# A change to a kernel

A Trainium2 kernel in Tile. Each change is traced through the code before it is run; then its result is given, and at the end why.

## The inputs

From the reference program:

~~~python
D_MODEL = 1024
BATCH = 1
SEQ = 256
DEPTH = 2
GRID_W = 64
CTX_LEN = 256
N_MIXERS = 2
HEAD_DIM = 64
N_HEADS = D_MODEL // HEAD_DIM
DECAY_LORA = 64
AAA_LORA = 64
GATE_LORA = 128
CONV_W = 3
N_EXPERTS = 16
N_GROUPS = 4
EXPERTS_PER_GROUP = N_EXPERTS // N_GROUPS
TOP_K = 2
EXPERT_DIM = 512
N_RWKV = (DEPTH + N_MIXERS - 1) // N_MIXERS
N_SCONV = DEPTH // N_MIXERS
RMS_EPS = 1e-6
GN_EPS = 64e-5
L2_EPS = 1e-12
kernel_name = 'hybrid_rwkv7_shortconv_grouped_moe_prefix_dit'
_drawn_inputs = setup_inputs
def setup_inputs(seed: int = 0) -> dict:
    key = jax.random.key(seed)
    ks = iter(jax.random.split(key, 48))
    def nrm(shape, scale):
        return scale * jax.random.normal(next(ks), shape, jnp.float32)
    def uni(shape, lo, hi):
        return jax.random.uniform(next(ks), shape, jnp.float32, lo, hi)
    d, na, nb = D_MODEL, N_RWKV, N_SCONV
    inv = d ** -0.5
    return {
        'x': nrm((BATCH, SEQ, d), 1.0),
        'c': nrm((BATCH, d), 1.0),
        'ctx': nrm((BATCH, CTX_LEN, d), 1.0),
        'c_ctx': nrm((d,), 1.0),
        'ada_w': nrm((DEPTH, d, 6 * d), 0.5 * inv),
        'ada_b': nrm((DEPTH, 6 * d), 0.01),
        'norm_g': 1.0 + nrm((DEPTH, 2, d), 0.02),
        'rw_mu': uni((na, 6, d), 0.0, 1.0),
        'rw_w_rkv': nrm((na, 3, d, d), inv),
        'rw_w0': uni((na, 2, d), -6.0, -1.0),
        'rw_w1': nrm((na, 2, d, DECAY_LORA), inv),
        'rw_w2': nrm((na, 2, DECAY_LORA, d), 0.1 * DECAY_LORA ** -0.5),
        'rw_a0': nrm((na, 2, d), 0.1),
        'rw_a1': nrm((na, 2, d, AAA_LORA), inv),
        'rw_a2': nrm((na, 2, AAA_LORA, d), 0.5 * AAA_LORA ** -0.5),
        'rw_g1': nrm((na, d, GATE_LORA), inv),
        'rw_g2': nrm((na, GATE_LORA, d), GATE_LORA ** -0.5),
        'rw_k_k': 0.85 + nrm((na, d), 0.05),
        'rw_k_a': 1.0 + nrm((na, d), 0.05),
        'rw_r_k': nrm((na, N_HEADS, HEAD_DIM), 0.1),
        'rw_gn_w': 1.0 + nrm((na, d), 0.02),
        'rw_gn_b': nrm((na, d), 0.01),
        'rw_w_o': nrm((na, d, d), inv),
        'sc_w_in': nrm((nb, d, 3 * d), inv),
        'sc_conv': nrm((nb, CONV_W, d), CONV_W ** -0.5),
        'sc_w_out': nrm((nb, d, d), inv),
        'router_w': nrm((d, N_EXPERTS), inv),
        'router_b': nrm((N_EXPERTS,), 0.01),
        'moe_w_gate': nrm((DEPTH, N_EXPERTS, d, EXPERT_DIM), inv),
        'moe_w_up': nrm((DEPTH, N_EXPERTS, d, EXPERT_DIM), inv),
        'moe_w_down': nrm((DEPTH, N_EXPERTS, EXPERT_DIM, d), EXPERT_DIM ** -0.5),
        'final_g': 1.0 + nrm((d,), 0.02),
    }
def setup_inputs(seed=0):
    import zlib
    import numpy as np
    out = dict(_drawn_inputs(seed))
    spreads = {}
    factors = {'rw_w1': 8.0,
     'rw_w2': 4.591,
     'rw_r_k': 3.033,
     'rw_gn_w': 11.347,
     'rw_gn_b': 40.907,
     'final_g': 23.84}
    for name, (base, spread) in spreads.items():
        noise = np.random.default_rng([zlib.crc32(name.encode()), seed]).standard_normal(out[name].shape)
        drawn = base * np.exp(spread * noise) if base else spread * noise
        out[name] = __import__('jax').numpy.asarray(drawn.astype(out[name].dtype))
    for name, factor in factors.items():
        out[name] = (out[name] * factor).astype(out[name].dtype)
    return out
~~~

## The kernel

This version passes the check below. Parts that the changes do not touch are left out, as marked.

~~~python
import itertools
from contextlib import ExitStack
import numpy as np
import concourse.bass as bass
import concourse.tile as tile
from concourse import mybir
F32 = mybir.dt.float32
F32R = mybir.dt.float32r
AF = mybir.ActivationFunctionType
ALU = mybir.AluOpType
AX = mybir.AxisListType
PSUM = bass.MemoryType.PSUM
DRAM = bass.MemoryType.DRAM
D = 1024
T = 256
TC = 256
TT = T + TC
P = 128
NB = D // P
CH = 64
NCH = TT // CH
E = 16
FE = 512
EPS_RMS = 1e-6
EPS_GN = 64e-5
EPS_L2 = 1e-24
SPLIT = 22
LATE = 1
ADA1 = (1, 1, 1, 1, 1, 1, 1, 1)
ADA2 = (1, 1, 0, 1, 0, 0, 1, 1)
# ... lines 31 to 37 stand in the diff
NRING = 9
L2E = (2,)
VB = 0
IFE = 16
EK = 3
FP = (0, 1)
IDD = 0
CI = 1
CN = 2
W2 = 4
WL = 2
WV = 2
SQ = 0
# ... lines 51 to 55 left out
WSB = 3
# ... lines 57 to 69 left out
OE = 0
OL = 0
CDEC = float(np.exp(-0.5))
_VN = [("c", 8), ("c_ctx", 8), ("ada_b", 96), ("norm_g", 32), ("mu", 48), ("w0", 16), ("a0", 16),
       ("k_k", 8), ("k_a", 8), ("r_k", 8), ("gn_w", 8), ("gn_b", 8), ("conv", 24), ("final_g", 8),
       ("rb", 16)]
VO = {}
NV = 0
for _n, _w in _VN:
# ... lines 79 to 85 stand in the diff
for _n, _w in _CN:
    CO[_n] = NC
    NC += _w
def _constants():
    c = np.zeros((P, NC), np.float32)
    p = np.arange(P)
    r = p % 64
    def put(name, a):
        a = np.broadcast_to(np.asarray(a, np.float32).reshape(a.shape[0], -1), (P, dict(_CN)[name]))
        c[:, CO[name]:CO[name] + a.shape[1]] = a
    s = np.arange(64)
    one = np.ones((P, 64))
    put("ident", np.eye(P))
    put("i2", r[:, None] == s[None])
    put("maskb", np.stack([s[None] < r[:, None], s[None] > 63 - r[:, None]], 1))
    put("unit", np.stack([p % 32 < 16, p % 32 >= 16], 1))
    put("maskg", np.stack([np.concatenate([one, r[:, None] <= s[None]], 1),
                           np.concatenate([one, 63 - r[:, None] >= s[None]], 1)], 1))
    put("maskh", r[:, None] >= s[None])
    put("hsel", np.stack([p < 64, p >= 64], 1))
    put("sel", np.stack([p % 32 == 0, p % 32 == 1], 1))
    put("one2", np.ones((P, 2)))
    put("ones", np.ones((P, P)))
    put("tri", p[:, None] < p[None])
# ... lines 110 to 115 stand in the diff
    def __init__(self, tc, nc, io):
        self.tc, self.nc, self.io = tc, nc, io
    def split(self, hi, lo, src):
        self.nc.scalar.copy(hi, src)
        self.nc.vector.tensor_sub(lo, src, hi.bitcast(F32))
    def mm3(self, out, lhs, rhs, start, stop):
        mm = self.nc.tensor.matmul
        mm(out, lhs[0], rhs[0], start=start, stop=False)
        mm(out, lhs[0], rhs[1], start=False, stop=False)
# ... lines 125 to 127 left out
    def k(self, name, a=0, b=None):
        w = dict(_CN)[name]
        t, o = (self.cst, 0) if CO[name] < NC1 else (self.cst2, NC1)
        return t[:, CO[name] - o + a:CO[name] - o + (w if b is None else b)]
    def wpiece(self, src, into=None):
        if into is not None:
            self.nc.sync.dma_start(into, src)
            return into
        nb, ne = self.nring, self.nextra
        self.nw += 1
        ring = self.ring if self.nw % (nb + ne) < nb else self.extra
        t = ring.tile([P, 2048], F32, tag="w", name="w")
        self.nc.sync.dma_start(t, src)
        return t
    def extra_ring(self, es, n, name):
        self.extra = es.enter_context(self.tc.tile_pool(name=name, bufs=n))
# ... lines 144 to 147 left out
    def ada(self, l, cg, into=None, ps=None, ws=None):
        nc = self.nc
        if ws is None:
            ws = [self.wpiece(self.io["ada"][l, cg][:, 2048 * hf:2048 * hf + 2048], into and into[hf])
                  for hf in range(2)]
        yield
        if ps is None:
            ps = self.ps_ada.tile([P, 512], F32, tag="ada", name="adaps")[:, :P]
        for kc in range(NB):
            w = ws[kc // 4][:, 512 * (kc % 4):512 * (kc % 4) + 512]
            for j in range(4):
                nc.tensor.matmul(ps[32 * j:32 * j + 32, :], self.sc[:, 2 * kc:2 * kc + 32], w[:, P * j:P * j + P],
                                 start=kc == 0, stop=kc == NB - 1)
        yield
        t = self.small.tile([P, 4, 32], F32, tag="adat", name="adat")
        nc.vector.transpose(out=t.rearrange("p q n -> p (q n)"), in_=ps)
        nc.vector.tensor_add(self.mod[l][:, cg * 4:cg * 4 + 4, :], t[:, :, 0:2],
                             self.v("ada_b", l * 48 + cg * 4, 4).unsqueeze(2).broadcast_to([P, 4, 2]))
    def adas(self, n):
        for _ in range(n):
            if self.todo:
                for _ in self.ada(*self.todo.pop(0)):
                    pass
                yield
    def rms_spread(self, ps, nt, pool, psum):
        nc = self.nc
        rs = pool.tile([P, 8], F32, tag="rsm", name="rs")[:, :2 * nt]
        nc.scalar.activation(rs, ps[:, :2 * nt], AF.Sqrt, bias=self.eps_rms, scale=1.0 / D)
        nc.vector.reciprocal(rs, rs)
        pb = psum.tile([P, 512], F32, tag="proj", name="rmspb")[:, :nt * P]
        for t in range(nt):
            nc.tensor.transpose(pb[:, t * P:t * P + P], rs[:, 2 * t:2 * t + 1].broadcast_to([P, P]), self.k("ident"))
        return pb
    def mod_cols(self, l, base, gi, which, name):
        nc = self.nc
        a = self.keep.tile([P, NB], F32, name=f"moda{name}")
        nc.vector.scalar_tensor_tensor(a, self.mod[l][:, base + 8:base + 16, which], 1.0,
                                       self.v("norm_g", gi * 8, 8), op0=ALU.add, op1=ALU.mult)
        return a, self.mod[l][:, base:base + 8, which]
    def setup(self, es):
        tc, nc, io = self.tc, self.nc, self.io
        self.nw, self.nextra, self.nring = 0, 0, 2
        self.keep = es.enter_context(tc.tile_pool(name="keep", bufs=1))
        self.ring = es.enter_context(tc.tile_pool(name="ring", bufs=2))
# ... lines 192 to 194 left out
        nc.scalar.dma_start(self.vec, io["vec"])
        self.cst = keep.tile([P, NC1], F32, name="cst")
        nc.scalar.dma_start(self.cst, io["cst"][:, :NC1])
# ... lines 198 to 204 left out
        nc.scalar.activation(self.sc[:, 0:2 * NB:2], self.v("c", 0, 8), AF.Silu)
        nc.scalar.activation(self.sc[:, 1:2 * NB:2], self.v("c_ctx", 0, 8), AF.Silu)
    def rwkv_proj(self, right):
        tc, nc, io = self.tc, self.nc, self.io
# ... lines 209 to 211 left out
        psr = right.enter_context(tc.tile_pool(name="p1pr", bufs=2, side="right", space=PSUM))
        with ExitStack() as es:
# ... lines 214 to 216 left out
            psl = es.enter_context(tc.tile_pool(name="p1ps", bufs=2, space=PSUM))
            self.extra_ring(es, 2, "p1ring")
            ps2 = es.enter_context(tc.tile_pool(name="p1n", bufs=2, space=PSUM))
            ps = Turns(psr, psl)
# ... lines 221 to 247 left out
                nc.tensor.matmul(pr[:, 2 * t:2 * t + 2], sq[2][:, t * P:t * P + P], self.k("one2"),
                                 start=True, stop=True)
# ... lines 250 to 291 left out
            def modulate(fb):
                f = slice(fb, fb + 1)
                with behind(gate if GM else []):
                    nc.vector.scalar_tensor_tensor(xx[:, fb, :], xx[:, fb, :], 0.5, xn[:, fb, :],
                                                   op0=ALU.mult, op1=ALU.subtract)
                    for (lo, hi, w), a, b in zip(rows, (ac, al), (bc, bl)):
                        nc.scalar.activation(xn[:, fb, lo:hi], xn[:, fb, lo:hi], AF.Identity, bias=b[:, f],
                                             scale=a[:, f])
# ... lines 300 to 349 left out
            def parts(w, first):
                wh, wl = [t.rearrange("p (f k m) -> p f k m", f=2, k=NB) for t in w]
                return [(first + f, wh[:, f], wl[:, f]) for f in range(2)]
            def proj_fm(x, wi, n, done, steps, begun=()):
                def piece(i):
# ... lines 355 to 383 left out
                    nc.tensor.transpose(ss[:, t * P:t * P + P], sq[:, t * P:t * P + P], self.k("ident"))
# ... lines 385 to 511 left out
    def rwkv_wkv(self, project_v, right, h, outer):
        tc, nc, io = self.tc, self.nc, self.io
        with ExitStack() as es:
            kw = dict(reuse_waits="tile")
            early = es.enter_context(ExitStack())
            two = early.enter_context(tc.tile_pool(name="p2two", bufs=2, **kw))
            el = early.enter_context(tc.tile_pool(name="p2el", bufs=1, **kw))
            st = early.enter_context(tc.tile_pool(name="p2st", bufs=1, **kw))
            pp = self.ps_ada
            pq_ = es.enter_context(tc.tile_pool(name="p2pq", bufs=4, space=PSUM, **kw))
# ... lines 522 to 588 left out
            def first(q, d):
# ... lines 590 to 596 left out
                ws = el.tile([P, TT], F32, tag="ws", name="ws")
                nc.scalar.activation(ws, wp, AF.Tanh, bias=wah[:, 8 * d + fb:8 * d + fb + 1], scale=0.5)
                at = el.tile([P, TT], F32, tag="at", name="at", bufs=2)
# ... lines 600 to 651 left out
                bt = el.tile([P, 4, P], F32, tag="ws", name="bt")
# ... lines 653 to 672 left out
                        nc.tensor.transpose(pat[:, j], al_bd[:, 4 * g + j], self.k("ident"))
# ... lines 674 to 678 left out
                            nc.tensor.transpose(pq[:, j], bt[:, j], self.k("ident"))
# ... lines 680 to 761 left out
            def chain(q):
                q.yt = yt = two2.tile([P, 2, P], F32, tag="yt", name="yt", bufs=1)
                po = [[None] * NCH for _ in range(2)]
                def where(i, d):
                    return i // 4, (3 - i % 4 if d else i % 4)
# ... lines 767 to 793 left out
                    nc.tensor.matmul(pbn[:, 2 * a:2 * a + 2], q.kdsum[:, a * P:a * P + P], self.k("hsel"),
                                     start=True, stop=True)
# ... lines 796 to 814 left out
                    nc.tensor.transpose(pyt[:, a * P:a * P + P], q.yt[:, a, :], self.k("ident"))
# ... lines 816 to 839 left out
            def urgent(gen, n):
                done = object()
# ... lines 842 to 859 left out
            pc = es.enter_context(tc.tile_pool(name="p2pc", bufs=2, space=PSUM, **kw))
# ... lines 861 to 863 left out
            nxt = load(1)
# ... lines 865 to 877 left out
            for fb in range(NB):
# ... lines 879 to 888 left out
                prev, cur, nxt = cur, nxt, nn
# ... lines 890 to 893 left out
            self.ws = es.enter_context(tc.tile_pool(name="wows", bufs=WSB))
            ro.begin()
            yh, yl = [t.rearrange("p t f -> p (t f)").rearrange("p (f t) -> p f t", t=T) for t in ro.h2t]
            acc = [pq_.tile([P, 2, T], F32, tag="q", name="oacc") for _ in range(4)]
# ... lines 898 to 919 left out
    def sources(self):
        io = self.io
# ... lines 922 to 939 left out
    def pump(self):
        while len(self.coming) + self.held < self.nring + self.nextra:
            src = next(self.src, None)
# ... lines 943 to 949 left out
    def done(self, n):
        self.held -= n
        self.pump()
# ... lines 953 to 975 left out
        pt = self.ps.tile([P, 512], F32, tag="m", name="fillps")
# ... lines 977 to 987 left out
    def dense(self, act, n, done, first=1, before=None, last=False):
        fo = 0
        while fo < NB:
            k = 1 if fo else first
            ws = [self.wnext(NB, NB - 1 - fo - i if last else AHEAD) for i in range(k)]
# ... lines 993 to 1005 left out
    def square(self, pool, h, fb, acc, dve=True):
# ... lines 1007 to 1012 left out
    def inv_rms(self, pool, acc, last, touch=None):
# ... lines 1014 to 1017 left out
                nc.tensor.matmul(pr[:, 2 * t:2 * t + 2], sq[:, t * P:t * P + P], self.k("one2"),
                                 start=i == 0, stop=i == 2)
# ... lines 1020 to 1029 left out
    def touch(self, func, after, scale=1.0):
        self.nc.scalar.activation(self.small.tile([P, 1], F32, tag="touch", name="touch"), after[:, 0:1], func,
                                  scale=scale)
# ... lines 1033 to 1042 left out
    def open_post(self, es):
        tc, nc, io = self.tc, self.nc, self.io
        post = es.enter_context(tc.tile_pool(name="post", bufs=1))
        self.extra_ring(es, NRING, "moring")
        self.src, self.loaded, self.ready, self.nsplit = self.sources(), [], [], 0
        self.coming, self.held, self.nused = [], 0, 0
# ... lines 1049 to 1053 left out
    def run(self, stop=None):
        tc, nc, io = self.tc, self.nc, self.io
        with ExitStack() as es:
# ... lines 1057 to 1063 left out
            with ExitStack() as e2:
                mid = e2.enter_context(tc.tile_pool(name="mid", bufs=1, side="right"))
                self.tw, self.ta = [[mid.tile([P, TT], F32R, name=f"{n}{d}") for d in range(2)] for n in ("tw", "ta")]
                self.sg = mid.tile([P, T], F32, name="sg")
                self.ps_ada = e2.enter_context(tc.tile_pool(name="psada", bufs=2, space=PSUM))
# ... lines 1069 to 1074 left out
            self.ps = es.enter_context(tc.tile_pool(name="ps", bufs=2, space=PSUM))
            self.moe(0, h, ro, lambda step: self.conv(h, step))
            self.moe(1, h, self.ro, lambda step: self.final(h, step))
    def final(self, h, step):
        tc, nc = self.tc, self.nc
        with self.tc.tile_pool(name="fin", bufs=2) as pool:
            hn = pool.tile([P, NB, T], F32, name="hn", bufs=1)
            acc = pool.tile([P, 4, T], F32, name="acc2", bufs=1)
# ... lines 1083 to 1095 left out
                        nc.tensor.matmul(pr[:, 2 * t:2 * t + 2], acc[:, a, t * P:t * P + P], self.k("one2"),
                                         start=a + t == 0, stop=a == 3, skip_group_check=True)
# ... lines 1098 to 1110 left out
    def conv(self, h, step):
        tc, nc, io = self.tc, self.nc, self.io
        n = T + 2
        with ExitStack() as es:
            narrow, self.ps = self.ps, Turns(self.ps, es.enter_context(tc.tile_pool(name="cvps", bufs=2, space=PSUM)))
            self.fill(*FILL[1])
            self.ro = ro = Routing(self, 1, h, self.ps, "m")
            self.ws = es.enter_context(tc.tile_pool(name="cvws", bufs=WSB))
            pool = es.enter_context(tc.tile_pool(name="cv", bufs=2))
            one = es.enter_context(tc.tile_pool(name="cv1", bufs=1))
# ... lines 1121 to 1124 left out
            acc = one.tile([P, 2, T], F32, name="acc1")
# ... lines 1126 to 1138 left out
            for fb in range(NB):
                last = self.square(pool, h, fb, acc, SQ & 1)
# ... lines 1141 to 1157 left out
            def b_done(fo, pt):
# ... lines 1159 to 1161 left out
                nc.scalar.activation(c, u[:, fo], AF.Copy, scale=self.v("conv", 8 + fo))
                c3 = c.rearrange("p (r w) -> p r w", w=64)
                u3 = u[:, fo].rearrange("p (r w) -> p r w", w=64)
                nc.vector.scalar_tensor_tensor(c3[:, :, 1:], u3[:, :, :63], self.v("conv", fo), c3[:, :, 1:],
                                               op0=ALU.mult, op1=ALU.add)
                nc.vector.scalar_tensor_tensor(c3[:, :, :63], u3[:, :, 1:], self.v("conv", 16 + fo), c3[:, :, :63],
                                               op0=ALU.mult, op1=ALU.add)
                nc.vector.scalar_tensor_tensor(c, t, cb, c, op0=ALU.add, op1=ALU.mult)
                self.split(oh[:, fo], ol[:, fo], c)
            self.pool_share = 3
            self.dense((xh, xl), n, c_done, first=2, before=norm)
# ... lines 1173 to 1178 left out
            self.dense((oh, ol), T, o_done, last=True)
            self.pool_share = 1 << 30
            ro.block(NB - 1)
            self.ps = narrow
    def first_max(self, oh, val, m, idx):
        nc = self.nc
        b = list(val.shape)
        nc.vector.tensor_reduce(m, val, axis=AX.X, op=ALU.max)
        nc.vector.tensor_tensor(out=oh, in0=val, in1=m.unsqueeze(2).broadcast_to(b), op=ALU.is_equal)
        nc.vector.tensor_mul(oh, oh, idx)
        return b
    def first_of(self, oh, first, idx):
        nc = self.nc
        nc.vector.tensor_reduce(first, oh, axis=AX.X, op=ALU.max)
        nc.vector.tensor_tensor(out=oh, in0=idx, in1=first.unsqueeze(2).broadcast_to(list(idx.shape)), op=ALU.is_equal)
    def route(self, ro, pool):
# ... lines 1195 to 1199 left out
        for t in range(2):
            nc.vector.scalar_tensor_tensor(s3[:, t], ro.raw[:, t], ro.rs[:, 2 * t:2 * t + 1], ro.shift,
                                           op0=ALU.mult, op1=ALU.add)
        nc.scalar.activation(s, s, AF.Sigmoid)
        self.touch(AF.Silu, s)
        ro.tokens()
        sel = tl(32, "r_sel")
        nc.vector.tensor_add(sel.rearrange("p (t e) -> p t e", t=2), s3,
                             self.v("rb", 0, 16).unsqueeze(1).broadcast_to([P, 2, 16]))
        def four(t):
            return t.rearrange("p (g e) -> p g e", e=4)
        lidx = four(self.k("lidx"))
        o1, o2 = tl(32, "r_o1"), tl(32, "r_o2")
        m1, m2, mi, gs, gm, gf = [tl(8, n) for n in ("r_m1", "r_m2", "r_mi", "r_gs", "r_gm", "r_gf")]
        self.first_max(four(o1), four(sel), m1, lidx)
        self.first_of(four(o1), mi, lidx)
        nc.vector.scalar_tensor_tensor(sel, o1, -3e30, sel, op0=ALU.mult, op1=ALU.add)
        self.first_max(four(o2), four(sel), m2, lidx)
# ... lines 1218 to 1220 left out
        gidx = self.k("gidx").rearrange("p (t g) -> p t g", t=2)
        self.first_max(h3, g3, gm[:, 0:2], gidx)
        self.first_of(h3, gf[:, 0:2], gidx)
        self.first_of(four(o2), mi, lidx)
        nc.vector.tensor_add(o1, o1, o2)
        nc.vector.tensor_mul(four(o1), four(o1), gh.unsqueeze(2).broadcast_to([P, 8, 4]))
        pk = self.ps.tile([P, 512], F32, tag="m", name="pk")
        nc.tensor.matmul(pk[:, 0:32], self.k("tri"), o1, start=True, stop=False, skip_group_check=True)
        nc.tensor.matmul(pk[:, 16:32], self.k("ones"), o1[:, 0:16], start=False, stop=True, skip_group_check=True)
        rank = tl(32, "r_rank")
        nc.vector.scalar_tensor_tensor(rank, pk[:, 0:32], 1.0, o1, op0=ALU.add, op1=ALU.mult)
        nc.vector.tensor_scalar_add(rank, rank, -1.0)
        return s, o1, rank
    def weights(self, pool, s, o):
# ... lines 1235 to 1238 left out
        c3 = cmb.rearrange("p (t e) -> p t e", t=2)
        nc.vector.tensor_reduce(den, c3, axis=AX.X, op=ALU.add)
        nc.vector.reciprocal(den, den)
        nc.vector.tensor_mul(c3, c3, den.unsqueeze(2).broadcast_to([P, 2, 16]))
        return cmb
    def counts(self, pool, o):
        nc = self.nc
        pk = self.ps.tile([P, 512], F32, tag="m", name="pc")
        for t in range(2):
# ... lines 1248 to 1254 stand in the diff
        return ci
    def moe(self, l, h, ro, then):
        tc, nc, io = self.tc, self.nc, self.io
        with ExitStack() as outer:
            psa = outer.enter_context(tc.tile_pool(name="mopa", bufs=1, space=PSUM))
            es = outer.enter_context(ExitStack())
            one, h2t = ro.one, ro.h2t
            es.push(ro.outer)
            psy = es.enter_context(tc.tile_pool(name="mopy", bufs=2, space=PSUM))
            ps = self.ps
            am, bm = ro.a, ro.b
            ro.norm(one)
            self.fill(*FILL[2 * l])
            s, o, rank = self.route(ro, one)
            self.filled()
            ro.close()
# ... lines 1271 to 1277 stand in the diff
                    rk = pool.tile([P, 32], F32, tag="rk", name="rk", bufs=1)
                    nc.vector.tensor_scalar_add(rk, rank, -float(off))
# ... lines 1280 to 1286 stand in the diff
                for t in range(2):
                    nc.tensor.transpose(pt[:, t * P:t * P + P], g[:, t, j].bitcast(F32), self.k("ident"))
                for t in range(2):
                    nc.tensor.matmul(pt[:, T:T + 1], g[:, t, j].bitcast(F32), cmb[:, t * E + e:t * E + e + 1],
# ... lines 1291 to 1298 stand in the diff
                    for f in range(step):
# ... lines 1300 to 1310 stand in the diff
                        else:
                            nc.scalar.activation(xe[:, fb], src, AF.Identity, bias=bm[:, fb:fb + 1],
                                                 scale=am[:, fb:fb + 1])
                    yield
            def again(src):
                def piece(k):
                    w = pool.tile([P, 1024], F32, tag="wov", name="wov")
# ... lines 1318 to 1385 stand in the diff
                    nc.vector.tensor_scalar(far, rank, 2.0 * SL, None, op0=ALU.is_ge)
                    nc.vector.tensor_mul(far, far, cmb)
                    xa = pool.tile([P, NB, T], F32, tag="xe", name="xa")
                    for fb in range(NB):
                        pt = ps.tile([P, 512], F32, tag="m", name="xops")
                        for t in range(2):
                            for i in range(2):
                                nc.tensor.matmul(pt[:, t * P:t * P + P], h2t[i][:, t, fb * P:fb * P + P].bitcast(F32),
                                                 self.k("ident"), start=i == 0, stop=i == 1)
                        nc.vector.tensor_scalar(xa[:, fb], pt[:, :T], am[:, fb:fb + 1], bm[:, fb:fb + 1],
                                                op0=ALU.mult, op1=ALU.add)
                    for e in range(E):
                        sgs = [pool.tile([P, FE], F32, tag=f"so{t}", name="so", bufs=1) for t in range(2)]
                        for i in range(2):
                            pts = [ps.tile([P, 512], F32, tag="m", name="wo_") for _ in range(2)]
                            for kc in range(NB):
                                w = pool.tile([P, 512], F32, tag="wov2", name="wov2")
                                nc.gpsimd.dma_start(w, io["wgu"][l, e][:, kc * 1024 + i * 512:kc * 1024 + i * 512 + 512])
                                for t in range(2):
                                    nc.tensor.matmul(pts[t], xa[:, kc, t * P:t * P + P], w,
                                                     start=kc == 0, stop=kc == NB - 1)
                            for t in range(2):
                                if i == 0:
                                    nc.scalar.activation(sgs[t], pts[t], AF.Silu)
                                else:
                                    nc.vector.scalar_tensor_tensor(sgs[t], sgs[t], far[:, t * E + e:t * E + e + 1],
                                                                   pts[t], op0=ALU.mult, op1=ALU.mult)
                        for t in range(2):
                            pt = ps.tile([P, 4, P], F32, tag="m", name="hetp")
                            for k in range(4):
                                nc.tensor.transpose(pt[:, k], sgs[t][:, k * P:k * P + P], self.k("ident"))
                            nc.vector.tensor_copy(sgs[t], pt.rearrange("p k s -> p (k s)"))
                        for i in range(2):
                            pts = [psy.tile([P, 512], F32, tag="y", name="yps") for _ in range(2)]
                            for k in range(4):
                                w = pool.tile([P, 512], F32, tag="wov2", name="wov2")
                                nc.gpsimd.dma_start(w, io["wd"][l, e][:, k * 1024 + i * 512:k * 1024 + i * 512 + 512])
                                for t in range(2):
                                    nc.tensor.matmul(pts[t], sgs[t][:, k * P:k * P + P], w, start=k == 0, stop=k == 3)
                            for t in range(2):
                                yo = pool.tile([P, 512], F32, tag="yo", name="yo", bufs=1)
                                nc.scalar.copy(yo, pts[t])
# ... lines 1428 to 1438 stand in the diff
            cmb = self.weights(one, s, o)
            ci = self.counts(one, o)
            over, most = [nc.values_load(ci[0:1, i:i + 1], min_val=0, max_val=m,
# ... lines 1442 to 1481 stand in the diff
class Turns:
    def __init__(self, *pools):
        self.pools, self.n = pools, 0
    def tile(self, *a, **kw):
        self.n += 1
        return self.pools[self.n % 2].tile(*a, **kw)
class Routing:
    def __init__(self, kern, l, h, ps, tag):
        self.kern, self.l, self.h, self.ps, self.tag = kern, l, h, ps, tag
        nc = kern.nc
        self.outer, self.es = ExitStack(), ExitStack()
        self.one = self.outer.enter_context(kern.tc.tile_pool(name=f"mo1{l}", bufs=1))
        self.h2t = [self.one.tile([P, 2, D], F32R, name=f"h2t{i}") for i in range(2)]
        pool = self.pool = self.es.enter_context(kern.tc.tile_pool(name=f"ro{l}", bufs=2))
        self.idrw = pool.tile([P, NB, P + E], F32, name="idrw", bufs=1)
        self.rwb = pool.tile([P, NB, E], F32, name="rwb", bufs=1)
        self.shift = pool.tile([P, E], F32, name="shift", bufs=1)
        self.ht = pool.tile([P, 2, NB, P], F32, name="ht", bufs=1)
        self.raw = pool.tile([P, 2, E], F32, name="raw", bufs=1)
        self.acc = pool.tile([P, 2, T], F32, name="acc3", bufs=1)
    def begin(self):
        nc, kern, rwb = self.kern.nc, self.kern, self.rwb
        self.a, self.b = kern.mod_cols(self.l, 24, 2 * self.l + 1, 0, f"m{self.l}")
        if IDD:
            (nc.scalar, nc.gpsimd, nc.sync)[IDD - 1].dma_start(
                self.idrw[:, :, :P], kern.io["cst"][:, CO["ident"]:CO["ident"] + P].unsqueeze(1).broadcast_to([P, NB, P]))
        else:
            nc.gpsimd.tensor_scalar_mul(self.idrw[:, :, :P], kern.k("ident").unsqueeze(1).broadcast_to([P, NB, P]), 1.0)
        nc.vector.tensor_mul(self.idrw[:, :, P:], kern.rw, self.a.unsqueeze(2).broadcast_to([P, NB, E]))
        nc.vector.tensor_mul(rwb, kern.rw, self.b.unsqueeze(2).broadcast_to([P, NB, E]))
        pc = self.tile("shiftps")
        nc.tensor.matmul(pc[:, :NB * E], kern.k("ones"), rwb.rearrange("p f e -> p (f e)"), start=True, stop=True)
        nc.vector.tensor_reduce(self.shift, pc[:, :NB * E].rearrange("p (f e) -> p e f", e=E), axis=AX.X, op=ALU.add)
    def tile(self, name):
        return self.ps.tile([P, 512], F32, tag=self.tag, name=name)
    def block(self, fb):
# ... lines 1518 to 1520 left out
        pt = self.tile("htps")[:, :2 * (P + E)].rearrange("p (t n) -> p t n", t=2)
        for t in range(2):
            nc.tensor.matmul(pt[:, t], self.h[:, fb, t * P:t * P + P], self.idrw[:, fb], start=True, stop=True)
        self.last = kern.square(self.pool, self.h, fb, self.acc)
# ... lines 1525 to 1529 left out
    def norm(self, pool):
        self.rs = self.kern.inv_rms(pool, self.acc, self.last, AF.Sigmoid)
    def tokens(self):
        nc = self.kern.nc
        for t in range(2):
            rs = self.rs[:, 2 * t:2 * t + 1]
            ht = self.ht[:, t].rearrange("p f n -> p (f n)")
            nc.scalar.activation(self.h2t[0][:, t], ht, AF.Copy, scale=rs)
            if t >= LOT:
                nc.vector.scalar_tensor_tensor(
                    self.h2t[1][:, t], ht, rs, self.h2t[0][:, t].bitcast(F32), op0=ALU.mult, op1=ALU.subtract)
            else:
                lo = self.idrw.rearrange("p f n -> p (f n)")[:, :D]
                nc.gpsimd.tensor_scalar_mul(lo, ht, rs)
                nc.gpsimd.tensor_sub(self.h2t[1][:, t], lo, self.h2t[0][:, t].bitcast(F32))
    def close(self):
        self.es.close()
def host_inputs(inp):
    f = {k: np.asarray(v, np.float32) if np.asarray(v).dtype != np.float32 else np.asarray(v)
         for k, v in inp.items()}
    def blocks(w, nf):
        kc, m = w.shape[0] // P, w.shape[1]
        return np.ascontiguousarray(
            w.reshape(kc, P, m // (nf * P), nf, P).transpose(2, 1, 3, 0, 4)).reshape(m // (nf * P), P, -1)
    def moving(w, n):
        kc, m = w.shape[0] // P, w.shape[1]
        return np.ascontiguousarray(w.reshape(kc, P, m // n, n).transpose(2, 1, 0, 3)).reshape(m // n, P, -1)
# ... lines 1557 to 1562 left out
    vec = np.concatenate([z.reshape(-1, P).T for z in cols]
                         + [np.broadcast_to(f["router_b"][None], (P, E))], 1)
# ... lines 1565 to 1584 left out
        np.stack([f[m].reshape(2, E, NB, P, FE) for m in ("moe_w_gate", "moe_w_up")], 4)
# ... lines 1586 to 1592 left out
def kernel(**inputs):
# ... lines 1594 to 1597 left out
    io, feed = {}, {}
    for name in _INS:
        feed[f"in_{name}"] = arrays[name]
        io[name] = nc.dram_tensor(f"in_{name}", arrays[name].shape, F32, kind="ExternalInput").ap()
    io["out"] = nc.dram_tensor("out_0", (P, NB * T), F32, kind="ExternalOutput").ap()
# ... lines 1603 to 1607 left out
~~~

## The check

Each version is built for the chip and then run in the instruction-level simulator with its race detector on. The run must end, and the outputs must be finite and agree with the reference within bounds. A version can fail by a data race, a semaphore race, a deadlock, NaN or inf, wrong values, a read of memory that it has not written, or a refusal by the build. The simulator fills memory that was never written with NaN and refuses most reads of bytes that still belong to an earlier tile. Tile gives a tile its slot at its first write; tiles of one tag take their slots in the order in which the code first writes them, while other ready work may be reordered; a deadlock over slots is found when the kernel is built. The race detector takes semaphore waits and drains, with what follows from them, as order. Queue order serves between TensorE's matmuls and transposes, except in the row-tile case below; on another engine it does not order a compute instruction's write after an earlier compute instruction's read, whatever the distance. It also counts as data races, when nothing orders them, two engines on one PSUM bank and 32-partition quadrant, reads included; two matmuls from different row tiles of one tiling mode into one bank and quadrant; and two Pool instructions in which different Q7 cores both read or both write the same 16 partitions, the cores being counted from each operand's start partition. A wait on an engine's compute instruction covers its earlier compute instructions. Most reads of SBUF or PSUM bytes last written under another tensor's name are refused, padding included.

## Change 1, to the kernel above

~~~diff
--- before.py
+++ after.py
@@ -31,7 +31,7 @@
 FILL = (((0, 10), (0, 11)), ((1, 4),), ((1, 11),))
 AHEAD = 2
 SL = 64
-EARLY = 2
+LATE = 12
 PH1 = (0, 0, 1, 1, 1)
 PV = 0
 LOT = 1
@@ -79,7 +79,7 @@
     VO[_n] = NV
     NV += _w
 _CN = [("ident", 128), ("i2", 64), ("maskb", 128), ("unit", 2), ("maskg", 256), ("maskh", 64),
-       ("hsel", 2), ("sel", 2), ("one2", 2), ("ones", 128), ("tri", 128), ("iota", 128), ("gidx", 8), ("lidx", 32), ("pow2", 16)]
+       ("hsel", 2), ("sel", 2), ("one2", 2), ("ones", 128), ("tri", 128), ("iota", 128), ("gidx", 8), ("lidx", 32), ("pow2", 16), ("slots", 16), ("iota2", 128)]
 NC1 = 128 + 64 + 128 + 2 + 256 + 64 + 2 + 2 + 2
 CO = {}
 NC = 0
@@ -110,6 +110,8 @@
     put("iota", np.broadcast_to(p[None] % SL, (P, P)))
     put("gidx", np.broadcast_to(4.0 - np.tile(np.arange(4), 2)[None], (P, 8)))
     put("lidx", np.broadcast_to(4.0 - np.tile(np.arange(4), 8)[None], (P, 32)))
+    put("slots", np.broadcast_to(np.where(np.arange(E) < E - 1, SL, 2 * SL)[None], (P, E)))
+    put("iota2", np.broadcast_to(p[None], (P, P)))
     put("pow2", np.broadcast_to(2.0 ** np.arange(16)[None], (P, 16)))
     return c
 class Kern:
@@ -1248,7 +1250,8 @@
             nc.tensor.matmul(pk[:, 0:16], self.k("ones"), o[:, t * 16:t * 16 + 16], start=t == 0, stop=t == 1)
         c = pool.tile([P, 18], F32, name="r_cnt", bufs=1)
         nc.vector.tensor_reduce(c[:, 17:18], pk[:, 0:16], axis=AX.X, op=ALU.max)
-        nc.vector.scalar_tensor_tensor(c[:, 0:16], pk[:, 0:16], float(SL), self.k("pow2"), op0=ALU.is_gt, op1=ALU.mult)
+        nc.vector.tensor_tensor(out=c[:, 0:16], in0=pk[:, 0:16], in1=self.k("slots"), op=ALU.is_gt)
+        nc.vector.tensor_mul(c[:, 0:16], c[:, 0:16], self.k("pow2"))
         nc.vector.tensor_reduce(c[:, 16:17], c[:, 0:16], axis=AX.X, op=ALU.add)
         ci = pool.tile([P, 2], mybir.dt.int32, name="r_cnti", bufs=1)
         nc.vector.tensor_copy(ci, c[:, 16:18])
@@ -1271,7 +1274,7 @@
             pool = es.enter_context(tc.tile_pool(name="mo", bufs=2))
             acc = [t[:, f] for t in [psa.tile([P, NB // 2, T], F32, name=f"acc{i}") for i in range(2)]
                    for f in range(NB // 2)]
-            def onehot(e0, ne, off, tag):
+            def onehot(e0, ne, off, tag, twice=True):
                 g = pool.tile([P, 2, ne, P], F32R, tag=tag, name=tag, bufs=1 if off else 2)
                 rk = rank
                 if off:
@@ -1280,7 +1283,8 @@
                 for j in range(ne):
                     for t in range(2):
                         e = t * E + e0 + j
-                        nc.vector.tensor_scalar(g[:, t, j], self.k("iota"), rk[:, e:e + 1], None, op0=ALU.is_equal)
+                        nc.vector.tensor_scalar(g[:, t, j], self.k("iota" if twice else "iota2"), rk[:, e:e + 1], None,
+                                                op0=ALU.is_equal)
                 return g
             def gates(g, j, e, gw, st):
                 pt = psy.tile([P, 512], F32, tag="y", name="gps")
@@ -1291,8 +1295,8 @@
                                      start=t == 0, stop=t == 1)
                 nc.scalar.copy(st, pt[:, :T])
                 nc.vector.tensor_copy(gw, pt[:, T:T + 1])
-            def gather(g, ne, xe, step=2, turns=(psy, psy)):
-                n = ne * SL
+            def gather(g, ne, n, xe, step=2, turns=(psy, psy)):
+                m = ne * n
                 for i in range(NB // step):
                     pl = turns[i % 2]
                     pt = pl.tile([P, 512], F32, tag="y" if pl is psy else "m", name="xeps")
@@ -1300,11 +1304,11 @@
                         fb = i * step + f
                         for j in range(4):
                             k, t = divmod(j, 2)
-                            nc.tensor.matmul(pt[:, f * n:f * n + n], h2t[k][:, t, fb * P:fb * P + P],
-                                             g[:, t, :, :SL], start=j == 0, stop=j == 3)
+                            nc.tensor.matmul(pt[:, f * m:f * m + m], h2t[k][:, t, fb * P:fb * P + P],
+                                             g[:, t, :, :n], start=j == 0, stop=j == 3)
                     for f in range(step):
                         fb = i * step + f
-                        src = pt[:, f * n:f * n + n].rearrange("p (e s) -> p e s", s=SL)
+                        src = pt[:, f * m:f * m + m].rearrange("p (e s) -> p e s", s=n)
                         if f % 2:
                             nc.vector.tensor_scalar(xe[:, fb], src, am[:, fb:fb + 1], bm[:, fb:fb + 1],
                                                     op0=ALU.mult, op1=ALU.add)
@@ -1318,68 +1322,83 @@
                     nc.gpsimd.dma_start(w, src[:, k * 1024:k * 1024 + 1024])
                     return w
                 return piece
-            def taken(ws):
+            def ring():
+                ws = []
                 def piece(k):
                     if k % 2 == 0:
                         ws.append(self.take())
                     return ws[-1][:, k % 2 * 1024:k % 2 * 1024 + 1024]
                 return piece
-            def kept(ws):
-                return lambda k: ws[k // 2][:, k % 2 * 1024:k % 2 * 1024 + 1024]
-            def gate_up(xe, j, piece, after=lambda k: None):
-                pt = ps.tile([P, 512], F32, tag="m", name="wup")
+            def release(k):
+                if k % 2:
+                    self.done(1)
+            def kept(k):
+                pass
+            def gate_up(x, piece, after):
+                n = x(0).shape[-1]
+                pt = [ps.tile([P, 512], F32, tag="m", name="wup") for _ in range(n // SL)]
+                gu = (pt[0][:SL], pt[0][SL:]) if n == SL else pt
                 for kc in range(NB):
                     w = piece(kc)
                     for i in range(2):
-                        nc.tensor.matmul(pt[SL * i:SL * i + SL], xe[:, kc, j], w[:, 512 * i:512 * i + 512],
+                        nc.tensor.matmul(gu[i], x(kc), w[:, 512 * i:512 * i + 512],
                                          start=kc == 0, stop=kc == NB - 1)
                     after(kc)
-                sg = pool.tile([SL, FE], F32, tag="sg", name="sgate")
-                nc.scalar.activation(sg, pt[:SL], AF.Silu)
-                nc.vector.tensor_mul(sg, sg, pt[SL:])
+                sg = pool.tile([n, FE], F32, tag=f"sg{n}", name="sgate", bufs=2 if n == SL else 1)
+                nc.scalar.activation(sg, gu[0], AF.Silu)
+                nc.vector.tensor_mul(sg, sg, gu[1])
                 return sg
-            def turn(sg, het):
-                pt = ps.tile([P, 4, SL], F32, tag="m", name="hetp")
+            def turn(sg):
+                n = sg.shape[0]
+                pt = ps.tile([P, 4, n], F32, tag="m", name="hetp")
                 for k in range(4):
-                    nc.tensor.transpose(pt[:, k], sg[:, k * P:k * P + P], self.k("ident")[:SL, :SL])
+                    nc.tensor.transpose(pt[:, k], sg[:, k * P:k * P + P], self.k("ident")[:n, :n])
+                het = pool.tile([P, 4, n], F32, tag=f"het{n}", name="het", bufs=2 if n == SL else 1)
                 nc.scalar.copy(het, pt)
                 return het
-            def hets():
-                return pool.tile([P, 4, SL], F32, tag="het", name="het")
-            def down(het, piece, gw, after=lambda k: None):
-                y = psy.tile([P, 512], F32, tag="y", name="y")
+            def down(het, piece, gw, after):
+                n = het.shape[-1]
+                ys = [psy.tile([P, 512], F32, tag="y", name="y") for _ in range(n // SL)]
+                ys = [ys[0][:SL], ys[0][SL:]] if n == SL else ys
                 for k in range(4):
                     w = piece(k)
                     for i in range(2):
-                        nc.tensor.matmul(y[SL * i:SL * i + SL], het[:, k], w[:, 512 * i:512 * i + 512],
-                                         start=k == 0, stop=k == 3)
+                        nc.tensor.matmul(ys[i], het[:, k], w[:, 512 * i:512 * i + 512], start=k == 0, stop=k == 3)
                     after(k)
-                yh = pool.tile([P, 512], F32R, tag="yh", name="yh")
-                yl = pool.tile([P, 512], F32R, tag="yl", name="yl")
-                nc.scalar.activation(yh, y, AF.Copy, scale=gw)
-                nc.vector.scalar_tensor_tensor(yl, y, gw, yh.bitcast(F32), op0=ALU.mult, op1=ALU.subtract)
-                return yh, yl
-            def scatter(yh, yl, st, first=False, last=False):
-                for q in range(4):
-                    for k, y in enumerate((yh, yl)):
-                        for i in range(2):
-                            r = slice(SL * i, SL * i + SL)
-                            nc.tensor.matmul(acc[4 * i + q], y[r, q * P:q * P + P], st[r],
-                                             start=first and q % 2 + k == 0, stop=last and k == 1,
+                if n == SL:
+                    out = [[pool.tile([P, 512], F32R, tag=f"yy{i}", name="yy")] for i in range(2)]
+                    parts = [[out[i][0][SL * (i ^ q):SL * (i ^ q) + SL] for q in range(2)] for i in range(2)]
+                    gws = [gw[:SL], gw[SL:]]
+                else:
+                    parts = out = [[pool.tile([P, 512], F32R, tag=f"y{q}{i}", name="yy", bufs=1) for q in range(2)]
+                                   for i in range(2)]
+                    gws = [gw, gw]
+                for i in range(2):
+                    nc.scalar.activation(parts[i][0], ys[i], AF.Copy, scale=gws[i])
+                    nc.vector.scalar_tensor_tensor(parts[i][1], ys[i], gws[i], parts[i][0].bitcast(F32),
+                                                   op0=ALU.mult, op1=ALU.subtract)
+                return out
+            def scatter(yy, st, first=False, last=False):
+                for i, y in enumerate(yy):
+                    for k, part in enumerate(y):
+                        for q in range(4):
+                            nc.tensor.matmul(acc[4 * i + q], part[:, q * P:q * P + P], st,
+                                             start=first and q % 2 + k == 0, stop=last and k == len(y) - 1,
                                              skip_group_check=True)
             def gate_tiles(tag=""):
                 st = pool.tile([P, T], F32R, tag="st" + tag, name="st", bufs=1 if tag else 3)
                 gw = pool.tile([P, 1], F32, tag="gw" + tag, name="gw", bufs=1 if tag else 3)
                 return gw, st
-            def many(e):
-                return tc.If((over & (1 << e)) > 0)
-            def more_up(e, piece, gw, st, het):
-                g = onehot(e, 1, SL, "go")
-                xe = pool.tile([P, NB, 1, SL], F32, tag="xo", name="xo", bufs=1)
-                for _ in gather(g, 1, xe):
-                    pass
-                gates(g, 0, e, gw, st)
-                turn(gate_up(xe, 0, piece), het)
+            def more(e):
+                with tc.If((over & (1 << e)) > 0):
+                    g = onehot(e, 1, SL, "go")
+                    xe = pool.tile([P, NB, 1, SL], F32, tag="xo", name="xo", bufs=1)
+                    for _ in gather(g, 1, SL, xe):
+                        pass
+                    gw, st = gate_tiles("o")
+                    gates(g, 0, e, gw, st)
+                    het = turn(gate_up(lambda kc: xe[:, kc, 0], again(io["wgu"][l, e]), kept))
+                    scatter(down(het, again(io["wd"][l, e]), gw, kept), st)
             def rest():
                 with tc.If(most > 2 * SL):
                     far = pool.tile([P, 32], F32, name="far", bufs=1)
@@ -1428,11 +1447,13 @@
                                 for f in range(4):
                                     nc.tensor.matmul(acc[i * 4 + f][:, t * P:t * P + P], yo[:, f * P:f * P + P],
                                                      self.k("ident"), start=False, stop=True, skip_group_check=True)
-            def group(e0, turns):
-                g = onehot(e0, 4, 0, "g")
-                xe = pool.tile([P, NB, 4, SL], F32, tag="xe", name="xe")
+            groups = [(0, 4, SL), (4, 4, SL), (8, 4, SL), (12, 3, SL), (E - 1, 1, 2 * SL)]
+            def group(i, turns):
+                e0, ne, n = groups[i]
+                g = onehot(e0, ne, 0, "g" if n == SL else "gl", n == SL)
+                xe = pool.tile([P, NB, ne, n], F32, tag="xe", name="xe")
                 gx.append((g, xe))
-                yield from gather(g, 4, xe, 2, turns)
+                yield from gather(g, ne, n, xe, 2, turns)
             gx = []
             for _ in group(0, (psy, ps)):
                 pass
@@ -1442,40 +1463,31 @@
                                          skip_runtime_bounds_check_because=why)
                           for i, (m, why) in enumerate((((1 << E) - 1, "one bit for each of the experts"),
                                                         (T, "a count of the T tokens")))]
-            out = nxt = None
+            out, nxt, left = None, iter(()), 0
             for e in range(E):
-                g, xe = gx[e // 4]
-                ws, early = [], e < EARLY
-                def release(k):
-                    if early and k % 2:
-                        self.done(1)
-                sg = gate_up(xe, e % 4, taken(ws), release)
+                i = next(i for i, (e0, ne, n) in enumerate(groups) if e0 <= e < e0 + ne)
+                e0, ne, n = groups[i]
+                for _ in nxt if e == e0 else ():
+                    pass
+                g, xe = gx[i]
+                sg = gate_up(lambda kc: xe[:, kc, e - e0], ring(), release)
                 gw, st = gate_tiles()
-                gates(g, e % 4, e, gw, st)
+                gates(g, e - e0, e, gw, st)
                 if out:
                     scatter(*out)
-                    out = None
-                if e % 4 == 0 and e + 4 < E:
-                    nxt = group(e + 4, (psy, psy))
-                if nxt and next(nxt, 0) == 0:
-                    nxt = None
-                og = (*gate_tiles("o"), pool.tile([P, 4, SL], F32, tag="heto", name="heto", bufs=1))
-                if not early:
-                    with many(e):
-                        more_up(e, kept(ws), *og)
-                    self.done(4)
-                wd = []
-                out = (*down(turn(sg, hets()), taken(wd), gw, release), st)
+                if e == e0 and i + 1 < len(groups):
+                    nxt = group(i + 1, (psy, psy))
+                het = turn(sg)
+                next(nxt, 0)
+                out = down(het, ring(), gw, release), st
                 if e == 0:
                     scatter(*out, first=True)
                     out = None
-                with many(e):
-                    if early:
-                        more_up(e, again(io["wgu"][l, e]), *og)
-                    scatter(*down(og[2], again(io["wd"][l, e]) if early else kept(wd), og[0]), og[1])
-                if not early:
-                    self.done(2)
-            rest()
+                if e == LATE:
+                    with tc.If(over > 0):
+                        for x in range(E - 1):
+                            more(x)
+                        rest()
             scatter(*out, last=True)
             es.close()
             then(lambda fb: self.residual(l, 5, fb, h, acc[fb]))
~~~

### Trace

1. The diff, in order.
   - `EARLY = 2` goes and `LATE = 12` arrives; a `LATE = 1` already stands above.
   - `_CN` gains `slots` (16 columns) and `iota2` (128), filled by two `put` lines.
   - `counts`: one fused compare-and-scale becomes `tensor_tensor` against `slots`, then a multiply by `pow2`.
   - `onehot` can use `iota2`; `gather` takes a slot count `n`.
   - `taken`/`kept` become `ring()`/`release`; `gate_up`, `turn`, `down` accept 64 or 128 slots, with tags `sg64/128`, `het64/128`, `yy0/1`, `y00..y11`.
   - `scatter` contracts over all 128 partitions.
   - `many`/`more_up` become `more(e)`, with its own `If`.
   - `group` uses a list of five groups, the last being expert 15 alone with 128 slots.
   - The expert loop now places all overflow work, `rest()` included, in one `If` after expert 12. Before, `rest()` came after all experts.

2. Constants. `put` writes `slots` and `iota2` at offsets past `NC1`, so `k` reads them from `cst2`. The load of `cst2` is in left-out lines. `NC` is computed from `_CN`, so the host array widens with it. Other users of `LATE` are not printed, so nothing rests on them.

3. `counts`: are the operands legal? `in0=pk[:, 0:16]` is PSUM and `self.k("slots")` SBUF, so only one PSUM tensor input. The multiply works in place on SBUF at one start partition. Expert 15 sets bit 15 only above 128, and `most` is still the largest count. Any count above 128 also sets an `over` bit, so `over > 0` covers `most > 2 * SL`. This closes.

4. `down` at n = 64: do hi and lo land where `scatter` expects them? `parts[i][q] = out[i][0][SL*(i^q):...]`.
   - i = 0: hi at partitions 0–63, lo at 64–127.
   - i = 1: hi at 64–127, lo at 0–63.
   
   `st` comes from a one-hot on `iota`, which is `p % 64`, so both halves of `st` are equal. One 128-row contraction therefore adds hi and lo. The vector op has one PSUM input, `parts[i][0]` in SBUF, and `gws[i]` starting at the same partition as that SBUF input (0, then 64). The Trainium skill's VectorE page ties its hang and the build refusal to SBUF inputs in different quadrants; here they agree. Only the output starts elsewhere. This closes.

5. Accumulation flags at expert 0. For each i, `start` holds at q = 0 and q = 2 with k = 0. Each `acc` tile is 4 KiB, two banks, with two 1 KiB blocks per bank. q = 0 clears the bank's bits, and q = 1 finds them clear and overwrites; q = 2 and 3 repeat this in the other bank. By the Trainium skill's PSUM page that is a sound idiom. Later scatters accumulate. This closes.

6. Expert 15 at n = 128. `gather` has m = 128, two blocks of 128 columns in one bank, and each finishes before the next starts. `gate_up` takes two `wup` tiles from `ps` (2 slots), both read before `hetp` is written. `down` takes two `y` tiles of `psy` (2 slots). The `st` rows are distinct because `iota2` is not folded. `scatter` runs k = 0 and 1 over hi and lo. Values close.

7. Ring accounting. `gate_up` takes on kc = 0, 2, 4, 6 and releases on 1, 3, 5, 7. `down` takes two and releases two. Four and two match, and nothing is held across the `If`. The overflow path uses `again`, on `pool` tag `wov`. This closes.

8. Pending tiles across the `If` at e = 12. `out` of expert 12 holds one slot each of `yy0` and `yy1`, scattered only at e = 13. Do the fifteen `more(x)` need both slots? Each `more` scatters its own `yy` before the next, so the second slot can serve them all from a free pool; expert 11's tiles were scattered earlier in iteration 12. `st` has 3 slots, and `sto`, `gwo`, `go`, `xo` are released inside. No cycle is shown here.

9. Tag `xe` across the same `If`. `pool` is `bufs=2`; `group` makes `xe` with `tag="xe"` and no `bufs`. `rest()` makes `xa = pool.tile([P, NB, T], F32, tag="xe", name="xa")`. Two slots serve all of them. Tracing who holds them:
   - e = 0: group 0 is filled before the loop; group 1 starts.
   - e = 8: group 2 is live; group 3 starts and is filled through e = 8..11, then drained at e = 12.
   - e = 11: the last read of group 2's `xe`, so its slot is free.
   - e = 12: i = 3, e0 = 12. `gate_up` reads `gx[3]`, block 0. Then `nxt = group(4, ...)`, and `next(nxt, 0)` runs `onehot`, creates the fifth `xe` and gathers step 0, writing `xe[:, 0]` and `xe[:, 1]`. That takes the slot of group 2.
   
   At the end of e = 12, group 3's `xe` still awaits the reads of experts 13 and 14, and group 4's awaits its remaining writes and expert 15.

10. Is there a third slot for `xa`? No: two slots, two live tiles. `rest()` is called in `if e == LATE:` inside `with tc.If(over > 0):`, and its own `If(most > 2 * SL)` is built whatever the data. The first write of `xa` needs the release of group 3's or group 4's tile. Those releases depend on `gate_up` of experts 13 and 14, or 15.

11. Can those later reads be moved ahead of the `If`, freeing a slot? Expert 13's reads of `xe` are matmuls into `wup`, a tile of `ps` with tag `m`. The `If` itself first writes `m` tiles: `wup` and `hetp` in `more`, `xops`, `wo_` and `hetp` in `rest`. Tiles of one tag are first written in code order, so expert 13's `wup` comes after all of the `If`'s. The contents of an `If` are also scheduled as a unit, not interleaved with outside instructions. So `xa` waits for a read of group 3 that must follow the block holding `xa`, and group 4's release lies later still. The cycle closes.

12. Comparison with the earlier placement: `rest()` then ran after expert 15, where only the fourth group's `xe` had been allocated last and its reads were traced, so a slot was available. The move to e = 12 after `next(nxt, 0)` is what makes three live tiles.

13. Space. New SBUF: `gl` 2 KiB, `sg128` 2 KiB, `het128` 2 KiB, `y00..y11` 8 KiB, and 576 bytes of constants, less `heto` 1 KiB. The total depends on left-out pools and cannot be formed, so a space refusal stays possible but unshown.

14. Weighing. The values, operands and ring counts traced in steps 3 to 7 close. The fault in steps 9 to 11 holds on every schedule and does not depend on token counts, since slots are assigned at build. The forecast is a deadlock over the two `xe` slots, found when the kernel is built.

Verdict before the run: it deadlocks (chance of passing: 8 in 100).

### Result

The version deadlocked.

~~~text
DeadlockException: Deadlock detected!
Tile yy_8770 (needed by I-8639, BassTileConditionalBlock from kernel.py::1487) is waiting for a slot of tag 'yy0' of pool 'mo' (bufs=2); only 1 of that tag's slots is held (by yy_8633), but this control-flow block can't start until as many are free as its body uses.
Tile w_13194 (needed by I-13195, InstDMACopy from kernel.py::142) is waiting for a slot of tag 'w' (without tag= or offset=, a tile's tag is its name) of pool 'moring' (bufs=9); all of that tag's slots are held by w_8482, w_8488, w_8494, w_8539, w_8545, w_8558, w_8576, w_8625, w_8631.
Tile w_13276 (needed by I-13277, InstDMACopy from kernel.py::142) is waiting for a slot of tag 'w' (without tag= or offset=, a tile's tag is its name) of pool 'ring' (bufs=2); all of that tag's slots are held by w_8564, w_8570.
If the tiles on a line above must be live at the same time, raise bufs= for their tag or give some of them another tag.
  line 1615, in kernel: with tile.TileContext(nc) as tc:
~~~

## Trying a fix

The message says that the conditional block of I-8639 needs as many free `yy0` slots as its body uses. The body runs `more(x)` fifteen times, so it wants both slots; expert 12's `out`, `yy_8633`, holds one and is scattered only at expert 13. Step 8 missed that reservation. The full `moring` and `ring` slots hold weights fetched ahead, likely a consequence. Steps 9 to 11 hold too: `xa` needs a slot of `xe`, while groups 3 and 4 hold both at expert 12. A repair must scatter `out` before `with tc.If(over > 0)` and enter it with one `xe` slot free, as after expert 11. That costs no SBUF, unlike new tags. `LATE = 12` also overwrites `LATE = 1`, likely read in left-out lines, so the new constant needs its own name.

~~~diff
--- before.py
+++ after.py
@@ -32,5 +32,5 @@
 AHEAD = 2
 SL = 64
-LATE = 12
+OVERFLOW_AT = 11
 PH1 = (0, 0, 1, 1, 1)
 PV = 0
@@ -1484,5 +1484,7 @@
                     scatter(*out, first=True)
                     out = None
-                if e == LATE:
+                if e == OVERFLOW_AT:
+                    scatter(*out)
+                    out = None
                     with tc.If(over > 0):
                         for x in range(E - 1):
~~~

At the end of expert 11 the early scatter leaves `yy0` and `yy1` free. Group 2's `xe` has had its last read and group 4 has not begun, so `xa` gets a slot. The `sg64` and `het64` tiles of expert 11 are consumed by then, as are its `m` and `y` tiles. Later experts still accumulate into `acc`. No space is added; the unprinted SBUF total and a fault hidden behind the deadlock remain the main risks. Chance of passing: 80 in 100.

The patched version passed the check.

The run confirms that the patched version builds and passes; it was not run on a chip. The patch cures the fault for the check. It gives up the place after expert 12 and expert 11's scatter delayed past expert 12's `gate_up`. "A repair must scatter `out`" is too strong: separate tags are another place to mend. No hunk was tested alone, and the new name rests on a guess at left-out lines.

## Why change 1 failed

The deciding rule comes from the message: a control-flow block waits until as many slots of a tag are free as its whole body uses for tiles first written in it, so here, where the body wants both `yy0` slots, a single free slot that the body could reuse in turn is not enough. The old code also held `yh` and `yl` across `with many(e):`, but each such body held at most one `down`, so one free slot of two sufficed.

On a chip. The build stops while the instructions are being ordered, so no program exists and nothing reaches a chip.

The trace in hindsight. The forecast outcome, a deadlock found at build, was right, but the message names `yy0` and not `xe`.

Step 8 is wrong where it says "the second slot can serve them all from a free pool", and so its "No cycle is shown here" fails.

Steps 9 and 10 count the `xe` tiles as the code does: two live and `xa` the third. The patched version removes that shortage by entering the block earlier. Whether it alone would deadlock was not run.

The patched version adds no tile and no tag and builds, so the space doubt of step 13 is settled.

To carry over. When work is gathered into one larger `tc.If`, count for each tag the slots its whole body uses and compare them with those free at its start, including tiles held for a use coded after the block.
